# A change to a kernel

A Trainium2 kernel in Tile. Each change is traced through the code before it is run; then its result is given, and at the end why.

## The inputs

From the reference program:

~~~python
D_MODEL = 1024
BATCH = 1
SEQ = 512
DEPTH = 1
N_META = 16
POOL_WIDTH = D_MODEL
POOL_GROUPS = 4
POOL_GROUP_DIM = POOL_WIDTH // POOL_GROUPS
POOL_WINDOWS = (2, 4, 8, 16)
SSM_EXPAND = 2
D_INNER = SSM_EXPAND * D_MODEL
SSM_HEAD_DIM = 64
SSM_HEADS = D_INNER // SSM_HEAD_DIM
SSM_GROUPS = 8
HEADS_PER_GROUP = SSM_HEADS // SSM_GROUPS
D_STATE = 128
CONV_WIDTH = 4
CHUNK = 128
D_XBC = D_INNER + 2 * SSM_GROUPS * D_STATE
D_FF = 4 * D_MODEL
N_BRANCHES = 2
EPS = 1e-5
OFF_POOL = 0
OFF_Z = OFF_POOL + POOL_WIDTH
OFF_XBC = OFF_Z + D_INNER
OFF_DT = OFF_XBC + D_XBC
OFF_GATE = OFF_DT + SSM_HEADS
IN_COLS = OFF_GATE + N_BRANCHES * D_MODEL
kernel_name = "hybrid_pool_ssd_gated_parallel"
_drawn_inputs = setup_inputs
def setup_inputs(seed: int = 0) -> dict:
    key = jax.random.key(seed)
    ks = jax.random.split(key, 24)
    f32 = jnp.float32
    nrm = lambda k, shape, s: jax.random.normal(k, shape, f32) * s
    dt_init = jnp.exp(jax.random.uniform(ks[9], (DEPTH, SSM_HEADS), f32, np.log(1e-3), np.log(1e-1)))
    return {
        "x": nrm(ks[0], (BATCH, SEQ, D_MODEL), 1.0),
        "meta_tokens": nrm(ks[1], (N_META, D_MODEL), 1.0),
        "mix_norm_w": 1.0 + nrm(ks[2], (DEPTH, D_MODEL), 0.02),
        "w_in": nrm(ks[3], (DEPTH, D_MODEL, IN_COLS), D_MODEL ** -0.5),
        "b_gate": nrm(ks[4], (DEPTH, N_BRANCHES * D_MODEL), 0.02),
        "pool_w_group": nrm(ks[5], (DEPTH, POOL_GROUPS, POOL_GROUP_DIM, POOL_GROUP_DIM), POOL_GROUP_DIM ** -0.5),
        "pool_scale": 1.0 + nrm(ks[6], (DEPTH, POOL_WIDTH), 0.02),
        "w_pool_up": nrm(ks[7], (DEPTH, POOL_WIDTH, D_MODEL), POOL_WIDTH ** -0.5),
        "conv_w": nrm(ks[8], (DEPTH, CONV_WIDTH, D_XBC), CONV_WIDTH ** -0.5),
        "conv_b": nrm(ks[10], (DEPTH, D_XBC), 0.02),
        "dt_bias": dt_init + jnp.log(-jnp.expm1(-dt_init)),
        "a_log": jnp.log(jax.random.uniform(ks[11], (DEPTH, SSM_HEADS), f32, 1.0, 16.0)),
        "d_skip": 1.0 + nrm(ks[12], (DEPTH, SSM_HEADS), 0.02),
        "ssd_norm_w": 1.0 + nrm(ks[13], (DEPTH, D_INNER), 0.02),
        "w_ssd_out": nrm(ks[14], (DEPTH, D_INNER, D_MODEL), D_INNER ** -0.5),
        "w_o": nrm(ks[15], (DEPTH, D_MODEL, D_MODEL), D_MODEL ** -0.5),
        "mlp_norm_w": 1.0 + nrm(ks[16], (DEPTH, D_MODEL), 0.02),
        "w_ff1": nrm(ks[17], (DEPTH, D_MODEL, D_FF), D_MODEL ** -0.5),
        "w_ff2": nrm(ks[18], (DEPTH, D_FF, D_MODEL), 0.5 * D_FF ** -0.5),
        "final_norm_w": 1.0 + nrm(ks[19], (D_MODEL,), 0.02),
    }
def setup_inputs(seed=0):
    import zlib
    import numpy as np
    out = dict(_drawn_inputs(seed))
    spreads = {}
    factors = {'mix_norm_w': 3.344,
     'b_gate': 8.0,
     'pool_scale': 6.852,
     'conv_b': 24.968,
     'd_skip': 64.0,
     'ssd_norm_w': 48.392,
     'mlp_norm_w': 16.776,
     'final_norm_w': 8.091}
    for name, (base, spread) in spreads.items():
        noise = np.random.default_rng([zlib.crc32(name.encode()), seed]).standard_normal(out[name].shape)
        drawn = base * np.exp(spread * noise) if base else spread * noise
        out[name] = __import__('jax').numpy.asarray(drawn.astype(out[name].dtype))
    for name, factor in factors.items():
        out[name] = (out[name] * factor).astype(out[name].dtype)
    return out
~~~

## The kernel

This version passes the check below. Parts that the changes do not touch are left out, as marked.

~~~python
from contextlib import ExitStack
import numpy as np
import concourse.bass as bass
from concourse import mybir
from concourse._compat import with_exitstack
from concourse.masks import make_identity
F32 = mybir.dt.float32
F32R = mybir.dt.float32r
AF = mybir.ActivationFunctionType
ALU = mybir.AluOpType
P = 128
D = 1024
SEQ = 512
NM = 16
L = SEQ + NM
HALF = L // 2
NK = D // P
G = 8
R = 4
HEADS = 32
HEAD = 64
DI = 2048
FF = 4096
EPS = 1e-5
WIN = (2, 4, 8, 16)
OFF_Z = 1024
OFF_XBC = 3072
OFF_DT = 7168
OFF_GATE = 7200
V_MIX, V_BG, V_PS, V_CW, V_CB, V_DS, V_SN, V_MN, V_DTB, V_AL = (
# ... lines 31 to 37 stand in the diff
WARM = 9
MQ = 80
@with_exitstack
def kernel_body(ctx: ExitStack, tc, xT, x, w, vec, fnw, out):
    nc = tc.nc
    act, dve, pe, pool = nc.scalar, nc.vector, nc.tensor, nc.gpsimd
    const = ctx.enter_context(tc.tile_pool(name="const", bufs=1, side="left"))
    wp = ctx.enter_context(tc.tile_pool(name="wp", bufs=4, side="left"))
    dram = ctx.enter_context(tc.tile_pool(name="dram", bufs=1, space=bass.MemoryType.DRAM))
    psa = ctx.enter_context(tc.tile_pool(name="psa", bufs=2, space=bass.MemoryType.PSUM))
    psb = ctx.enter_context(tc.tile_pool(name="psb", bufs=4, space=bass.MemoryType.PSUM))
    nblk = [0]
    def block_tiles():
        b = nblk[0]
        nblk[0] += 1
        return (b, wp.tile([P, 1024], F32, tag="raw", name=f"raw{b}", bufs=3),
                wp.tile([P, 1024], F32R, tag="whi", name=f"whi{b}"),
                wp.tile([P, 1024], F32R, tag="wlo", name=f"wlo{b}"))
    def block_part(t, c):
        b, raw, hi, lo = t
        nc.sync.dma_start(raw[:, c], w[b, :, c])
        act.copy(hi[:, c], raw[:, c])
        dve.tensor_tensor(lo[:, c], raw[:, c], hi[:, c].bitcast(F32), op=ALU.subtract)
    ahead = []
    depth = [0]
    def block():
        while len(ahead) <= depth[0]:
            ahead.append(block_tiles())
            block_part(ahead[-1], slice(0, 1024))
        return ahead.pop(0)[2:]
    def units():
        while True:
            hi, lo = block()
            for j in range(NK):
                yield hi[:, j * P : (j + 1) * P], lo[:, j * P : (j + 1) * P]
    def mm3(ps, a, b, first, last):
        (ah, al), (bh, bl) = a, b
        pe.matmul(ps, ah, bh, start=first, stop=False)
        pe.matmul(ps, ah, bl, start=False, stop=False)
        pe.matmul(ps, al, bh, start=False, stop=last)
    ident = const.tile([P, P], F32, name="ident")
    make_identity(nc, ident)
    ones_r = const.tile([P, P], F32R, name="ones_r")
    ones_f = const.tile([P, P], F32, name="ones_f")
    dve.memset(ones_f, 1.0)
    dve.tensor_copy(ones_r, ones_f)
    tri = const.tile([P, P], F32, name="tri")
    pool.affine_select(out=tri, in_=ones_f, compare_op=ALU.is_ge, fill=0.0, base=0,
                       pattern=[[1, P]], channel_multiplier=-1)
    sel = const.tile([P, 2, P], F32, name="sel")
    dve.tensor_copy(sel[:, 0, :], ident[:, P - 1 : P].to_broadcast([P, P]))
    dve.tensor_copy(sel[:, 1, :], ident[:, NM - 1 : NM].to_broadcast([P, P]))
    eps = const.tile([P, 1], F32, name="eps")
    dve.memset(eps, EPS)
    vs = const.tile([P, V_N], F32, name="vs")
    nc.scalar.dma_start(vs, vec)
    def col(off, i, n=P):
        return vs[:n, off + i : off + i + 1]
    dtok = const.tile([P, 2, 4, HEADS], F32, name="dtok")
# ... lines 97 to 102 stand in the diff
    uh = [up.tile([P, 64 + SEQ], F32R, name=f"uh{k}")[:, 64 - NM :] for k in range(NK)]
    ul = [up.tile([P, 64 + SEQ], F32R, name=f"ul{k}")[:, 64 - NM :] for k in range(NK)]
    gc_stack = ExitStack()
    gc = gc_stack.enter_context(tc.tile_pool(name="gc", bufs=2, side="left", reuse_waits="tile"))
    bm = gc.tile([MQ, P], F32R, name="bm", bufs=1)
    xm = gc.tile([MQ, R, HEAD], F32R, name="xm", bufs=1)
    dve.tensor_scalar(bm, ones_f[:MQ], 0.0, None, op0=ALU.mult)
    for i in range(2):
        dve.tensor_scalar(xm[:, 2 * i : 2 * i + 2, :].rearrange("p r d -> p (r d)"), ones_f[:MQ], 0.0, None,
                          op0=ALU.mult)
    m1p = ctx.enter_context(tc.tile_pool(name="m1p", bufs=1, side="right", reuse_waits="tile"))
    m1 = [m1p.tile([P, SEQ], F32, tag=f"m1_{d}", name=f"m1_{d}") for d in range(NK)]
    def psum2(name):
        return psa.tile([P, 1024], F32, tag="mm", name=name)
    def psum1(name):
        return psb.tile([P, 512], F32, tag="s", name=name)
    def proj_step(outs, k, wblk, rhs):
        wh, wl = (t[:, k * P : (k + 1) * P] for t in wblk)
        for o, c in outs:
            pe.matmul(o, wh, rhs[0][k][:, c], start=k == 0, stop=False)
            pe.matmul(o, wh, rhs[1][k][:, c], start=False, stop=False)
        for o, c in outs:
            pe.matmul(o, wl, rhs[0][k][:, c], start=False, stop=k == NK - 1)
    def proj(outs, wblk, rhs):
        for k in range(NK):
            proj_step(outs, k, wblk, rhs)
    def wide(ps, skip=0):
        h = (L - skip) // 2
        runs = [(ps[:, 512 - h : 512], slice(skip, skip + h)),
                (ps[:, 512 : 512 + h], slice(skip + h, L))]
        return runs, ps[:, 512 - h : 512 + h]
    def narrow(ps):
        return [(ps, slice(NM, L))]
    pre_stack = ExitStack()
    pre = pre_stack.enter_context(tc.tile_pool(name="pre", bufs=1, side="right"))
    xt = [pre.tile([P, L], F32, name=f"xt{k}") for k in range(NK)]
    xh = [pre.tile([P, 64 + SEQ], F32R, name=f"xh{k}")[:, 64 - NM :] for k in range(NK)]
    xl = [pre.tile([P, 64 + SEQ], F32R, name=f"xl{k}")[:, 64 - NM :] for k in range(NK)]
    pre.tile([P, 40], F32, name="x_pad")
    rsb = pre.tile([P, L], F32, name="rsb")
    q = pre.tile([P, L], F32, name="q")
    X, U = (xh, xl), (uh, ul)
    H = HEADS
    pdt = [psum1(f"pdt{i}") for i in range(2)]
    dt_runs = [(pdt[0][:, : NM + 256], slice(0, NM + 256)), (pdt[1][:, :256], slice(NM + 256, L))]
    pB = psum2("px0_16")
    runsB, viewB = wide(pB)
    wdt, wB = block_tiles(), block_tiles()
    b, raw, hi, lo = wdt
    nc.sync.dma_start(raw[:, :256], w[b, :, :256])
    spread = lambda t: t.rearrange("p (k c h) -> p k c h", c=4, h=HEADS)
    once = raw[:, :256].rearrange("p (k h) -> p k h", h=HEADS).unsqueeze(2).to_broadcast([P, NK, 4, HEADS])
    for n in range(WARM):
        pe.matmul(pdt[1].rearrange("p (a b) -> p a b", a=4), ones_r,
                  ones_r.unsqueeze(1).to_broadcast([P, 4, P]), start=True, stop=True)
    def x_load(k):
        nc.sync.dma_start(xt[k], xT[:, k, :])
    def x_split(k):
        act.activation(xh[k], xt[k], AF.Copy, scale=col(V_MIX, k))
        dve.scalar_tensor_tensor(xl[k], xt[k], col(V_MIX, k), xh[k].bitcast(F32),
                                 op0=ALU.mult, op1=ALU.subtract)
    x_load(0)
    act.copy(spread(hi)[:, :2], once[:, :2])
    dve.tensor_tensor(spread(lo)[:, :2], once[:, :2], spread(hi)[:, :2].bitcast(F32), op=ALU.subtract)
    x_split(0)
    block_part(wB, slice(0, 256))
    x_load(1)
    proj_step(dt_runs, 0, wdt[2:], X)
    proj_step(runsB, 0, wB[2:], X)
    x_split(1)
    act.copy(spread(hi)[:, 2:], once[:, 2:])
    dve.tensor_tensor(spread(lo)[:, 2:], once[:, 2:], spread(hi)[:, 2:].bitcast(F32), op=ALU.subtract)
    x_load(2)
    block_part(wB, slice(256, 1024))
    proj_step(dt_runs, 1, wdt[2:], X)
    proj_step(runsB, 1, wB[2:], X)
    def square(k):
        if k == 0:
            act.activation(q, xt[k], AF.Square)
        else:
            s = pre.tile([P, L], F32, tag="sq", name=f"sq{k}", bufs=2)
            act.activation(s, xt[k], AF.Square)
            dve.tensor_tensor(q, q, s, op=ALU.add)
    for k in range(2, NK):
# ... lines 187 to 189 left out
        proj_step(dt_runs, k, wdt[2:], X)
        proj_step(runsB, k, wB[2:], X)
        square(k - 2)
    for k in (NK - 2, NK - 1):
        square(k)
    def col_sums(name, qt, n2, tags, bufs=1):
        qh = n2.tile(list(qt.shape), F32R, tag=tags[0], name=f"qh{name}", bufs=bufs)
        ql = n2.tile(list(qt.shape), F32R, tag=tags[1], name=f"ql{name}", bufs=bufs)
        act.copy(qh, qt)
        dve.tensor_tensor(ql, qt, qh.bitcast(F32), op=ALU.subtract)
        return qh, ql
    NT = L // 6
    pn = psum1("pn1")
    for c in range(6):
        pe.matmul(pn[:NT, c : c + 1], q[:, c * NT : (c + 1) * NT], ones_f[:, :1], start=True, stop=True)
    rs = pre.tile([NT, 6], F32, name="rs")
    rsh = pre.tile([NT, 6], F32R, name="rsh")
    rsl = pre.tile([NT, 6], F32R, name="rsl")
    act.activation(rs, pn[:NT, :6], AF.Sqrt, bias=eps[:NT], scale=1.0 / D)
    dve.reciprocal(rs, rs)
    dve.tensor_copy(rsh, rs)
    dve.tensor_tensor(rsl, rs, rsh.bitcast(F32), op=ALU.subtract)
    dg = []
    for t, name in ((rsh, "dgh"), (rsl, "dgl")):
        d = pre.tile([NT, 6, NT], F32R, tag="sq", name=name, bufs=2)
        dve.tensor_tensor(d, ident[:NT, :NT].unsqueeze(1).to_broadcast([NT, 6, NT]),
                          t.bitcast(F32).unsqueeze(2).to_broadcast([NT, 6, NT]), op=ALU.mult)
        dg.append(d)
    for i in range(2):
        pb = psum1(f"pb1_{i}")
        c = slice(3 * i, 3 * i + 3)
        for n in range(2):
            pe.matmul(pb[:, : 3 * NT], ones_r[:NT], dg[n][:, c, :].rearrange("p a b -> p (a b)"),
                      start=n == 0, stop=n == 1)
        act.copy(rsb[:, i * HALF : (i + 1) * HALF], pb[:, :HALF])
    dts = ExitStack()
    dp = dts.enter_context(tc.tile_pool(name="dp", bufs=1, side="right"))
    W = P + NM
# ... lines 228 to 230 left out
    for c in range(4):
        r = slice(c * H, (c + 1) * H)
        src = pdt[0][r, NM + c * P : NM + (c + 1) * P] if c < 2 else pdt[1][r, (c - 2) * P : (c - 1) * P]
        dve.tensor_tensor(v[r, :P], src, rsb[r, NM + c * P : NM + (c + 1) * P], op=ALU.mult)
    dve.tensor_tensor(v[:, P:], pdt[0][:, :NM], rsb[:, :NM], op=ALU.mult)
    act.activation(e, v, AF.Abs, bias=col(V_DTB, 0))
    act.activation(e, e, AF.Exp, scale=-1.0)
    ea = dp.tile([P, 1], F32, name="ea")
    act.activation(ea, col(V_AL, 0), AF.Exp)
    dve.tensor_scalar(s, e, 2.0, None, op0=ALU.add)
# ... lines 241 to 244 left out
    for k in range(6, 0, -1):
        dve.scalar_tensor_tensor(pl, pl, 1.0 / (2 * k + 1), s2, op0=ALU.add, op1=ALU.mult)
    dve.scalar_tensor_tensor(pl, pl, 1.0, s, op0=ALU.add, op1=ALU.mult)
    dve.tensor_scalar(v, v, col(V_DTB, 0), 0.0, op0=ALU.add, op1=ALU.max)
    dve.scalar_tensor_tensor(dt, pl, 2.0, v, op0=ALU.mult, op1=ALU.add)
    dve.tensor_scalar(v, dt, ea, -1.0, op0=ALU.mult, op1=ALU.mult)
    for c in (slice(0, P), slice(P, W)):
        n = c.stop - c.start
        dve.tensor_tensor_scan(acs[:, c], ones_f[:, :n], v[:, c], 0.0, op0=ALU.mult, op1=ALU.add)
    acs_d = dram.tile([H, SEQ], F32, name="acs_d")
    for c in range(4):
        nc.gpsimd.dma_start(acs_d[:, c * P : (c + 1) * P], acs[c * H : (c + 1) * H, :P])
    pt = psum1("pt_dt")
    for j, src in enumerate((dt, acs)):
        pe.transpose(pt[:, j * P : (j + 1) * P], src[:, :P], ident)
        pe.transpose(pt[:NM, 256 + j * H : 256 + (j + 1) * H], src[:H, P:], ident[:H, :H])
    dve.tensor_copy(dtok.rearrange("p a c h -> p (a c h)"), pt[:, :256])
    dve.tensor_copy(dtm.rearrange("p a h -> p (a h)"), pt[:NM, 256 : 256 + 2 * H])
    pq = psum1("pq_dt")
    pe.matmul(pq[:, :128], sel[:, 0, :], dtok[:, 1, :, :].rearrange("p c h -> p (c h)"),
              start=True, stop=True)
    pe.matmul(pq[:NM, 128 : 128 + H], sel[:NM, 1, :NM], dtm[:, 1, :], start=True, stop=True)
    fl = lambda t: t.rearrange("p c h -> p (c h)")
    dve.tensor_tensor(fl(dec), pq[:, :128], fl(dtok[:, 1, :, :]), op=ALU.subtract)
    dve.tensor_tensor(decm, pq[:NM, 128 : 128 + H], dtm[:, 1, :], op=ALU.subtract)
    act.activation(fl(dec), fl(dec), AF.Exp)
# ... lines 271 to 276 stand in the diff
            act.copy(uh[k], xt[k])
            dve.tensor_tensor(ul[k], xt[k], uh[k].bitcast(F32), op=ALU.subtract)
    def conv(dst, src, ct):
        n = dst.shape[-1]
        e = src.shape[-1] - n
        act.activation(dst, src[:, e:], AF.Identity, bias=col(V_CB, ct), scale=col(V_CW, ct * 4 + 3))
        for j in range(1, 4):
# ... lines 284 to 290 stand in the diff
        ct = gc.tile([P, SEQ], F32, tag="ct", name=f"ct{g}")
        zt = gc.tile([P, 2, SEQ], F32, tag="zt", name=f"zt{g}", bufs=1)
        return xc, bt, ct, zt
    def first_raw(name, ps, skip):
        r = pre.tile([P, L - skip], F32, tag="raw0", name=f"raw0_{name}", bufs=4)
# ... lines 296 to 462 stand in the diff
        if first:
# ... lines 464 to 472 stand in the diff
    dts.close()
    pre_stack.close()
    gs = gc_stack.enter_context(tc.tile_pool(name="gs", bufs=1, side="left", reuse_waits="tile"))
    yp = ctx.enter_context(tc.tile_pool(name="yp", bufs=8, side="right", reuse_waits="tile"))
    acc_stack = ExitStack()
    accp = acc_stack.enter_context(tc.tile_pool(name="accp", bufs=1, side="right", reuse_waits="tile"))
    acc = [accp.tile([P, SEQ], F32, tag=f"acc{d}", name=f"acc{d}") for d in range(NK)]
    ys = []
    def ssd_out(d, ps, ks):
        wh, wl = block()
# ... lines 483 to 512 stand in the diff
    gp_stack = ExitStack()
    gtp = gp_stack.enter_context(tc.tile_pool(name="gtp", bufs=2, side="left", reuse_waits="tile"))
    pool_stack = ExitStack()
    gp = pool_stack.enter_context(tc.tile_pool(name="gp", bufs=2, side="left", reuse_waits="tile"))
    wo_stack = ExitStack()
    wop = wo_stack.enter_context(tc.tile_pool(name="wop", bufs=1, side="right", reuse_waits="tile"))
    yps = {}
    def pool_tile(t):
        win = WIN[t // 2]
        ps = psum2(f"pp{t}")
        skip = min(NM - win, NM - 4)
        runs, view = wide(ps, skip)
        proj(runs, block(), U)
        u = gp.tile([P, L], F32, tag="pu", name=f"pu{t}")
        act.copy(u[:, skip:], view)
        s, wdt, lo_ = u, 1, skip
        while wdt < win:
            o = gp.tile([P, L], F32, tag="pw", name=f"pw{t}_{wdt}")
            lo2 = lo_ + wdt
            dve.tensor_tensor(o[:, lo2:], s[:, lo2:], s[:, lo_ : L - wdt], op=ALU.add)
            s, lo_, wdt = o, lo2, 2 * wdt
        dve.scalar_tensor_tensor(s[:, NM:], s[:, NM:], 1.0 / win, u[:, NM:],
                                 op0=ALU.mult, op1=ALU.subtract)
        ph = gp.tile([P, SEQ], F32R, tag="ph", name=f"ph{t}", bufs=3)
        pl_ = gp.tile([P, SEQ], F32R, tag="pl", name=f"pl{t}", bufs=3)
        act.copy(ph, s[:, NM:])
        dve.tensor_tensor(pl_, s[:, NM:], ph.bitcast(F32), op=ALU.subtract)
        return ph, pl_
    def pool_mix(gi, pooled, wgb):
        ps = [psum1(f"pg{gi}_{j}") for j in range(2)]
        wh, wl = wgb
        for j in range(2):
            for k in range(2):
                o = (gi % 2) * 512 + k * 256 + j * P
                mm3(ps[j], (wh[:, o : o + P], wl[:, o : o + P]), pooled[k], k == 0, k == 1)
        for j in range(2):
            t = 2 * gi + j
            h = yp.tile([P, SEQ], F32R, tag="yh", name=f"yph{t}")
            l = yp.tile([P, SEQ], F32R, tag="yl", name=f"ypl{t}")
            act.activation(h, ps[j], AF.Copy, scale=col(V_PS, t))
            dve.scalar_tensor_tensor(l, ps[j], col(V_PS, t), h.bitcast(F32),
                                     op0=ALU.mult, op1=ALU.subtract)
            yps[t] = (h, l)
    def gate_ssd(d):
        ps = psum1(f"pgs{d}")
        proj(narrow(ps), block(), U)
        gt = gtp.tile([P, SEQ], F32, tag="gt", name=f"gs{d}")
        act.activation(gt, ps, AF.Sigmoid, bias=col(V_BG, NK + d))
        return gt
    pend = [pool_tile(2 * POOL_ORDER[0] + i) for i in range(2)]
    un = units()
    for d in range(NK):
        ps = psum2(f"psl{d}")[:, :SEQ]
        for k in (14, 15):
            mm3(ps, next(un), ys[k], k == 14, k == 15)
        dve.tensor_tensor(acc[d], acc[d], ps, op=ALU.add)
    wgb = block()
    for n, gi in enumerate(POOL_ORDER):
        nxt = []
        if n < 3:
            nxt.append(pool_tile(2 * POOL_ORDER[n + 1]))
        if n == 0:
            gate_pool(NK - 1)
        if n == 3:
            gts = [gate_ssd(MERGE[0])]
        if n == 2:
            wgb = block()
        pool_mix(gi, pend, wgb)
        if n < 3:
            nxt.append(pool_tile(2 * POOL_ORDER[n + 1] + 1))
        pend = nxt
    pool_stack.close()
    mg_stack = ExitStack()
    mgp = mg_stack.enter_context(tc.tile_pool(name="mgp", bufs=1, side="right", reuse_waits="tile"))
    T1, T2 = slice(0, 256), slice(256, 512)
    F = {}
    def halves(names, src, hi, lo, cs):
        act.copy(hi[:, cs], src)
        dve.tensor_tensor(lo[:, cs], src, hi[:, cs].bitcast(F32), op=ALU.subtract)
        for n, name in enumerate(names):
            c = slice(cs.start + 256 * n, cs.start + 256 * (n + 1))
            F[name] = (hi[:, c], lo[:, c])
    a1h = [mgp.tile([P, SEQ], F32R, name=f"a1h{i}") for i in range(2)]
    a1l = mgp.tile([P, SEQ], F32R, name="a1l")
    def factor11(k, lo):
        hi = a1h[k // 2][:, 256 * (k % 2) : 256 * (k % 2) + 256]
        halves([("A11", k)], acc[k][:, T1], hi, lo, T1)
    def lows(k):
        if k == 0:
            return [mgp.tile([P, SEQ], F32R, name=f"l0_{i}") for i in range(3)]
        return [p.tile([P, SEQ], F32R, tag=f"{t}{d}", name=f"l{k}_{t}{d}")
                for p, t in ((m1p, "m1_"), (accp, "acc")) for d in (k - 1, k + 3)]
    def factors(d):
# ... lines 606 to 610 left out
        a1, a2 = acc[k], acc[d]
        s12, s43 = m1[k], m1[d]
        dve.tensor_tensor(s12[:, T1], a1[:, T2], a2[:, T2], op=ALU.subtract)
        dve.tensor_tensor(s12[:, T2], s12[:, T1], a1[:, T1], op=ALU.subtract)
        dve.tensor_tensor(s43[:, T1], a2[:, T1], s12[:, T2], op=ALU.add)
        dve.tensor_tensor(s43[:, T2], a1[:, T1], a1[:, T2], op=ALU.subtract)
# ... lines 617 to 619 left out
        for names, t, name, lo in ((("S1", "S2"), s12, "sa", ls[0]), (("A12", "A22"), a2, "a2", ls[1]),
                                   (("S4", "S3"), s43, "sb", ls[2])):
            hi = mgp.tile([P, SEQ], F32R, name=f"{name}h{k}")
            halves([(n, k) for n in names], t, hi, lo, slice(0, SEQ))
    woq = {}
    def wo_load(name, i, pool=wop):
        b = nblk[0]
        nblk[0] += 1
        t = pool.tile([P, 1024], F32, name=f"wo{name}_{i}")
        nc.sync.dma_start(t, w[b])
        woq[name, i] = t
    def split(src):
        hi = wp.tile([P, 1024], F32R, tag="whi", name=f"shi{nsplit[0]}")
# ... lines 633 to 635 left out
        dve.tensor_tensor(lo, src, hi.bitcast(F32), op=ALU.subtract)
# ... lines 637 to 642 left out
    first = []
# ... lines 644 to 650 left out
        ps = psum2(f"pup{d}")[:, :SEQ]
# ... lines 652 to 655 left out
        dve.tensor_tensor(acc[d], acc[d], gts[n], op=ALU.mult)
        dve.tensor_tensor(m1[d], m1[d], ps, op=ALU.mult)
        dve.tensor_tensor(acc[d], acc[d], m1[d], op=ALU.add)
# ... lines 659 to 672 left out
    vh = [yp.tile([P, SEQ], F32R, tag="yh", name=f"vh{k}") for k in range(NK)]
    vl = [yp.tile([P, SEQ], F32R, tag="yl", name=f"vl{k}") for k in range(NK)]
    def wo_prod(ps, name, wts, start, stop, ts=(0, 1)):
# ... lines 676 to 684 left out
    def onto(T, half, pst, op, t=None):
# ... lines 686 to 698 left out
    def turn(pts, T, half, ts=(0, 1)):
        for kk in range(4):
            k = 4 * half + kk
            for t in ts:
                o = (kk % 2) * 256 + t * P
                pe.transpose(pts[kk // 2][:, o : o + P], ht[:, 2 * T + t, k * P : (k + 1) * P], ident)
# ... lines 705 to 739 left out
    pt = banks("ptA")
# ... lines 741 to 747 left out
    pt = [pp[:, :512], pp[:, 512:]]
# ... lines 749 to 754 left out
    pt = banks("ptC")
# ... lines 756 to 767 left out
        ps, wh, wl = p
# ... lines 769 to 833 left out
    def prod(ps, c, seg, wt, first, last, ts=(0, 1)):
        hh, hl = rel[c]
        wh, wl = wt
        for t in ts:
            for p in range(2):
                st = slice(t * P, (t + 1) * P)
# ... lines 840 to 853 left out
    def squares(t, c, n):
        act.activation(junk[:, : c.stop - c.start], ht[:, t, c], AF.Square, accum_out=fs[:, t, n : n + 1])
    outs = {}
    def finish(t, n):
        rt = fa.tile([P, 2], F32, name=f"rt{t}")
        o = outs[t]
        if n == 3:
            dve.tensor_tensor(fs[:, t, 1:2], fs[:, t, 0:1], fs[:, t, 1:2], op=ADD)
        dve.tensor_scalar(rt[:, 0:1], fs[:, t, n - 2 : n - 1], 1.0 / D, be[:, t : t + 1], op0=ALU.mult, op1=ALU.add)
        act.activation(rt[:, 1:2], fs[:, t, n - 1 : n], AF.Sqrt, bias=rt[:, 0:1], scale=1.0 / D)
        rt = rt[:, 1:2]
        dve.reciprocal(rt, rt)
        act.activation(o[:, :384], o[:, :384], AF.Copy, scale=rt)
        nc.scalar.dma_start(out[t * P : (t + 1) * P, :384], o[:, :384])
        dve.tensor_scalar(o[:, 384:], o[:, 384:], rt, None, op0=ALU.mult)
        nc.sync.dma_start(out[t * P : (t + 1) * P, 384:], o[:, 384:])
    order = [(c, f) for c in range(NC) for f in range(4)]
    for _ in range(6):
# ... lines 872 to 913 left out
    for k, half in ((1, 0), (1, 1), (0, 1), (0, 0)):
        wq[k, half] = split(quarter(f"w{k}{half}_"))
    lastp = psum2("last")
    for t in range(4):
        T, st = t // 2, slice((t % 2) * P, (t % 2 + 1) * P)
        n = 0
        for half in range(2):
# ... lines 921 to 944 left out
def _weight_blocks(i):
# ... lines 946 to 964 left out
    def gate(d):
# ... lines 966 to 1011 left out
        for k, half in ((1, 0), (1, 1), (0, 1), (0, 0)):
# ... lines 1013 to 1017 left out
    for _ in range(6):
# ... lines 1019 to 1021 left out
        for _ in range(3 if c > 4 else 4):
# ... lines 1023 to 1035 left out
def kernel(**inputs):
# ... lines 1037 to 1050 left out
    args = [nc.dram_tensor(n, a.shape, mybir.dt.from_np(a.dtype), kind="ExternalInput").ap()
            for n, a in arrays.items()]
    args.append(nc.dram_tensor("out_dram", (SEQ, D), F32, kind="ExternalOutput").ap())
# ... lines 1054 to 1057 left out
~~~

## The check

Each version is built for the chip and then run in the instruction-level simulator with its race detector on. The run must end, and the outputs must be finite and agree with the reference within bounds. A version can fail by a data race, a semaphore race, a deadlock, NaN or inf, wrong values, a read of memory that it has not written, or a refusal by the build. The simulator fills memory that was never written with NaN and refuses most reads of bytes that still belong to an earlier tile. Tile gives a tile its slot at its first write; tiles of one tag take their slots in the order in which the code first writes them, while other ready work may be reordered; a deadlock over slots is found when the kernel is built. The race detector takes semaphore waits and drains, with what follows from them, as order. Queue order serves between TensorE's matmuls and transposes, except in the row-tile case below; on another engine it does not order a compute instruction's write after an earlier compute instruction's read, whatever the distance. It also counts as data races, when nothing orders them, two engines on one PSUM bank and 32-partition quadrant, reads included; two matmuls from different row tiles of one tiling mode into one bank and quadrant; and two Pool instructions in which different Q7 cores both read or both write the same 16 partitions, the cores being counted from each operand's start partition. A wait on an engine's compute instruction covers its earlier compute instructions. Most reads of SBUF or PSUM bytes last written under another tensor's name are refused, padding included.

## Change 1, to the kernel above

~~~diff
--- before.py
+++ after.py
@@ -31,7 +31,7 @@
     0, 8, 24, 32, 160, 192, 208, 224, 232, 233)
 V_N = 234
 GATES_FIRST = 3
-GATE_AT = {1: 3, 2: 4, 3: 5, 5: 6}
+GATE_AT = {1: 3, 2: 4, 3: 5, 6: 6}
 POOL_ORDER = (3, 2, 1, 0)
 MERGE = (0, 4, 1, 5, 2, 6, 3, 7)
 WO_ORDER = [(q, i) for q in ("b11", "b12", "b22") for i in range(2)]
@@ -97,6 +97,7 @@
     dtm = const.tile([NM, 2, HEADS], F32, name="dtm")
     dec = const.tile([P, 4, HEADS], F32, name="dec")
     cdec = const.tile([P, 4, HEADS], F32, name="cdec")
+    nacs = const.tile([P, 4, HEADS], F32, name="nacs")
     decm = const.tile([NM, HEADS], F32, name="decm")
     u_stack = ExitStack()
     up = u_stack.enter_context(tc.tile_pool(name="up", bufs=1, side="left"))
@@ -271,6 +272,7 @@
     act.activation(decm, decm, AF.Exp)
     act.activation(fl(cdec), pq[:, :128], AF.Exp)
     dve.tensor_tensor(decm, dtm[:, 0, :], decm, op=ALU.mult)
+    dve.tensor_scalar(fl(nacs), fl(dtok[:, 1, :, :]), -1.0, None, op0=ALU.mult)
     def norm_u():
         for k in range(NK):
             dve.scalar_tensor_tensor(xt[k], xt[k], col(V_MIX, k), rsb, op0=ALU.mult, op1=ALU.mult)
@@ -284,7 +286,8 @@
             o = max(0, j - e)
             dve.scalar_tensor_tensor(dst[:, o:], src[:, e + o - j : e + n - j],
                                      col(V_CW, ct * 4 + 3 - j), dst[:, o:], op0=ALU.mult, op1=ALU.add)
-        act.activation(dst, dst, AF.Silu)
+    def silu(t):
+        act.activation(t, t, AF.Silu)
     def group_tiles(g):
         xc = gc.tile([P, 2, L], F32, tag="xc", name=f"xc{g}")
         bt = gc.tile([P, L], F32, tag="bt", name=f"bt{g}")
@@ -296,167 +299,158 @@
         act.copy(r, ps)
         dve.tensor_tensor(r, r, rsb[:, skip:], op=ALU.mult)
         return r
-    def group_proj(g, cur, gate=None):
-        first = g == 0
+    def tiles_of(g, cur):
         xc, bt, ct, zt = cur
-        for dst, t, skip in ((bt, 16 + g, 0), (ct, 24 + g, NM - 4), (xc[:, 0, :], 2 * g, 0),
-                             (xc[:, 1, :], 2 * g + 1, 0)):
-            if first and dst is bt:
+        return ((bt, 16 + g, 0), (ct, 24 + g, NM - 4), (xc[:, 0, :], 2 * g, 0), (xc[:, 1, :], 2 * g + 1, 0))
+    def first_group(cur):
+        zt = cur[3]
+        for dst, t, skip in tiles_of(0, cur):
+            if t == 16:
                 view = viewB
             else:
-                runs, view = wide(psum2(f"px{g}_{t}"), skip)
-                proj(runs, block(), X if first else U)
-            conv(dst, first_raw(t, view, skip) if first else view, t)
-            yield
-        if gate is not None:
-            gate_pool(gate)
-            yield
-        ps = psum2(f"pz{g}")
+                runs, view = wide(psum2(f"px0_{t}"), skip)
+                proj(runs, block(), X)
+            conv(dst, first_raw(t, view, skip), t)
+            silu(dst)
+        ps = psum2("pz0")
         for i in range(2):
-            proj(narrow(ps[:, i * SEQ : (i + 1) * SEQ]), block(), X if first else U)
-            if gate is None and i == 0:
-                yield
-        zf = zt.rearrange("p i t -> p (i t)")
-        if first:
-            dve.tensor_tensor(zt, ps.rearrange("p (i t) -> p i t", i=2),
-                              rsb[:, NM:].unsqueeze(1).to_broadcast([P, 2, SEQ]), op=ALU.mult)
-            act.activation(zf, zf, AF.Silu)
-        else:
-            act.activation(zf, ps, AF.Silu)
-        yield
+            proj(narrow(ps[:, i * SEQ : (i + 1) * SEQ]), block(), X)
+        dve.tensor_tensor(zt, ps.rearrange("p (i t) -> p i t", i=2),
+                          rsb[:, NM:].unsqueeze(1).to_broadcast([P, 2, SEQ]), op=ALU.mult)
+        silu(zt.rearrange("p i t -> p (i t)"))
+    def xbc_tile(g, cur, n):
+        dst, t, skip = tiles_of(g, cur)[n]
+        runs, view = wide(psum2(f"px{g}_{t}"), skip)
+        proj(runs, block(), U)
+        return lambda: conv(dst, view, t)
+    def z_half(ps, i):
+        proj(narrow(ps[:, i * SEQ : (i + 1) * SEQ]), block(), U)
     def bc(ap, n):
         return ap.unsqueeze(len(ap.shape)).to_broadcast(list(ap.shape) + [n])
-    def ssd(g, cur):
-        xc, bt, ct, zt = cur
-        hs = slice(R * g, R * g + R)
-        tok = lambda c: slice(NM + c * P, NM + (c + 1) * P)
-        ctok = lambda c: slice(c * P, (c + 1) * P)
-        flat = lambda t: t.rearrange("p r d -> p (r d)")
-        abc = gs.tile([P, R, SEQ], F32, tag="abc", name=f"abc{g}")
-        nc.gpsimd.dma_start(abc, acs_d[hs, :].partition_broadcast(P))
-        xdt = gs.tile([P, 4, R, 64], F32, tag="xdt", name=f"xdt{g}")
-        xdm = gs.tile([NM, R, 64], F32, tag="xdm", name=f"xdm{g}")
-        btok = gs.tile([P, 3, P], F32, tag="btok", name=f"btok{g}")
-        ptb = psum1(f"ptb{g}")
-        for c in range(3):
-            pe.transpose(ptb[:, c * P : (c + 1) * P], bt[:, tok(c)], ident)
-        pe.transpose(ptb[:NM, 3 * P :], bt[:, :NM], ident)
-        act.copy(btok.rearrange("p c n -> p (c n)"), ptb[:, : 3 * P])
-        hi, mid, low = slice(0, NM), slice(32, 32 + NM), slice(64, 64 + NM)
-        pbm = ptb[:NM, 3 * P :]
-        act.copy(bm[hi], pbm)
-        act.copy(bm[mid], pbm)
-        dve.tensor_tensor(bm[low], pbm, bm[hi].bitcast(F32), op=ALU.subtract)
-        pm = psum1(f"ptm{g}")
-        for i in range(2):
-            pe.transpose(pm[:NM, i * P : (i + 1) * P], xc[:, i, :NM], ident)
-        dve.tensor_tensor(xdm, pm[:NM, :256].rearrange("p (r d) -> p r d", r=R),
-                          bc(decm[:, hs], 64), op=ALU.mult)
-        dve.tensor_copy(xm[hi], xdm)
-        dve.tensor_copy(xm[low], xdm)
-        dve.tensor_tensor(xm[mid], xdm, xm[hi].bitcast(F32), op=ALU.subtract)
-        for b in range(2):
-            pt = psum1(f"ptx{g}_{b}")
-            for c in range(2):
-                for i in range(2):
-                    o = c * 256 + i * P
-                    pe.transpose(pt[:, o : o + P], xc[:, i, tok(2 * b + c)], ident)
-            dve.tensor_tensor(xdt[:, 2 * b : 2 * b + 2, :, :],
-                              pt.rearrange("p (c r d) -> p c r d", c=2, r=R),
-                              bc(dtok[:, 0, 2 * b : 2 * b + 2, hs], 64), op=ALU.mult)
-        xdd = gs.tile([P, 3, R, 64], F32, tag="xdd", name=f"xdd{g}")
-        dve.tensor_tensor(xdd, xdt[:, :3, :, :], bc(dec[:, :3, hs], 64), op=ALU.mult)
-        eb = gs.tile([P, 2, SEQ], F32, tag="eb", name=f"eb{g}")
-        ap = abc.rearrange("p (i j) l -> p i j l", j=2)
-        for j in range(2):
-            js = slice(64 * j, 64 * j + 64)
-            act.activation(eb[js, :, :], ap[js, :, j, :], AF.Exp)
-        dm = abc.rearrange("p r (c l) -> p r c l", c=4)
-        for r in range(R):
+    class Scan:
+        def __init__(self, g, cur):
+            self.g, self.cur = g, cur
+            self.hs = slice(R * g, R * g + R)
+            self.abc = gs.tile([P, R, SEQ], F32, tag="abc", name=f"abc{g}")
+            nc.gpsimd.dma_start(self.abc, acs_d[self.hs, :].partition_broadcast(P))
+            self.dm = self.abc.rearrange("p r (c l) -> p r c l", c=4)
+        def turn(self):
+            g, hs = self.g, self.hs
+            xc, bt, ct, zt = self.cur
+            self.xdt = xdt = gs.tile([P, 4, R, 64], F32, tag="xdt", name=f"xdt{g}")
+            xdm = gs.tile([NM, R, 64], F32, tag="xdm", name=f"xdm{g}")
+            self.btok = gs.tile([P, 3, P], F32, tag="btok", name=f"btok{g}")
+            ptb = psum1(f"ptb{g}")
+            for c in range(3):
+                pe.transpose(ptb[:, c * P : (c + 1) * P], bt[:, tok(c)], ident)
+            pe.transpose(ptb[:NM, 3 * P :], bt[:, :NM], ident)
+            hi, mid, low = slice(0, NM), slice(32, 32 + NM), slice(64, 64 + NM)
+            pbm = ptb[:NM, 3 * P :]
+            act.copy(bm[hi], pbm)
+            act.copy(bm[mid], pbm)
+            act.copy(self.btok.rearrange("p c n -> p (c n)"), ptb[:, : 3 * P])
+            dve.tensor_tensor(bm[low], pbm, bm[hi].bitcast(F32), op=ALU.subtract)
+            pm = psum1(f"ptm{g}")
+            for i in range(2):
+                pe.transpose(pm[:NM, i * P : (i + 1) * P], xc[:, i, :NM], ident)
+            dve.tensor_tensor(xdm, pm[:NM, :256].rearrange("p (r d) -> p r d", r=R),
+                              bc(decm[:, hs], 64), op=ALU.mult)
+            dve.tensor_copy(xm[hi], xdm)
+            dve.tensor_copy(xm[low], xdm)
+            dve.tensor_tensor(xm[mid], xdm, xm[hi].bitcast(F32), op=ALU.subtract)
+            for b in range(2):
+                pt = psum1(f"ptx{g}_{b}")
+                for c in range(2):
+                    for i in range(2):
+                        o = c * 256 + i * P
+                        pe.transpose(pt[:, o : o + P], xc[:, i, tok(2 * b + c)], ident)
+                dve.tensor_tensor(xdt[:, 2 * b : 2 * b + 2, :, :],
+                                  pt.rearrange("p (c r d) -> p c r d", c=2, r=R),
+                                  bc(dtok[:, 0, 2 * b : 2 * b + 2, hs], 64), op=ALU.mult)
+            self.xdd = gs.tile([P, 3, R, 64], F32, tag="xdd", name=f"xdd{g}")
+            dve.tensor_tensor(self.xdd, xdt[:, :3, :, :], bc(dec[:, :3, hs], 64), op=ALU.mult)
+        def spread(self):
+            self.eb = gs.tile([P, 2, SEQ], F32, tag="eb", name=f"eb{self.g}")
+            ap = self.abc.rearrange("p (i j) l -> p i j l", j=2)
+            for j in range(2):
+                js = slice(64 * j, 64 * j + 64)
+                act.activation(self.eb[js, :, :], ap[js, :, j, :], AF.Exp)
+        def decays(self, rs):
+            for r in rs:
+                for c in range(4):
+                    a = self.dm[:, r, c, :]
+                    act.activation(a, a, AF.Exp, bias=nacs[:, c, R * self.g + r : R * self.g + r + 1])
+        def states(self):
+            g, hs, btok, xdd = self.g, self.hs, self.btok, self.xdd
+            xc, bt, ct, zt = self.cur
+            pc = psum1(f"pcb{g}")
             for c in range(4):
-                if r < 2:
-                    act.activation(dm[:, r, c, :], dm[:, r, c, :], AF.Relu, scale=-1.0,
-                                   bias=dtok[:, 1, c, R * g + r : R * g + r + 1])
-                else:
-                    dve.tensor_scalar(dm[:, r, c, :], dm[:, r, c, :], dtok[:, 1, c, R * g + r : R * g + r + 1],
-                                      0.0, op0=ALU.subtract, op1=ALU.min)
-        act.activation(abc[:, :2], abc[:, :2], AF.Exp, scale=-1.0)
-        act.activation(abc[:, 2:], abc[:, 2:], AF.Exp)
-        yield
-        pc = psum1(f"pcb{g}")
-        for c in range(4):
-            pe.matmul(pc[:, c * P : (c + 1) * P], bt[:, tok(c)], ct[:, ctok(c)], start=True, stop=True)
-        cbm = gs.tile([P, 4, P], F32, tag="cbm", name=f"cbm{g}")
-        dve.tensor_tensor(cbm, pc.rearrange("p (c l) -> p c l", c=4),
-                          tri.unsqueeze(1).to_broadcast([P, 4, P]), op=ALU.mult)
-        st = [gs.tile([P, R, 64], F32, tag=f"st{c}", name=f"st{c}_{g}") for c in range(4)]
-        pss = [psum1(f"pst{g}_{b}") for b in range(2)]
-        pv = [pss[c // 2][:, (c % 2) * 256 : (c % 2) * 256 + 256] for c in range(4)]
-        pe.matmul(pv[0], bm, flat(xm), start=True, stop=True)
-        for c in range(3):
-            pe.matmul(pv[c + 1], btok[:, c, :], xdd[:, c, :, :].rearrange("p r d -> p (r d)"),
-                      start=True, stop=True)
-        act.copy(flat(st[0]), pv[0])
-        for c in range(3):
-            dve.tensor_tensor(st[c + 1], st[c], bc(cdec[:, c, hs], 64), op=ALU.mult)
-            dve.tensor_tensor(flat(st[c + 1]), flat(st[c + 1]), pv[c + 1], op=ALU.add)
-        dve.tensor_tensor(dm, dm, cbm.unsqueeze(1).to_broadcast([P, R, 4, P]), op=ALU.mult)
-        yield
-        yield
-        yt = gs.tile([P, 2, SEQ], F32, tag="yt", name=f"yt{g}")
-        po = [psum1(f"po{g}_{i}") for i in range(2)]
-        py = [psum1(f"py{g}_{i}") for i in range(2)]
-        for i in range(2):
-            for c in range(4):
-                pe.matmul(po[i][:, c * P : (c + 1) * P],
-                          flat(st[c])[:, i * P : (i + 1) * P], ct[:, ctok(c)], start=True, stop=True)
-        for i in range(2):
-            for c in range(4):
-                for j in range(2):
-                    r = 2 * i + j
-                    pe.matmul(py[i][64 * j : 64 * j + 64, c * P : (c + 1) * P],
-                              xdt[:, c, r, :], dm[:, r, c, :], start=True, stop=True)
-        for i in range(2):
-            y = yt[:, i, :]
-            dve.tensor_tensor(y, po[i], eb[:, i, :], op=ALU.mult)
-            dve.tensor_tensor(y, y, py[i], op=ALU.add)
-            dve.scalar_tensor_tensor(y, xc[:, i, NM:], col(V_DS, 2 * g + i), y,
-                                     op0=ALU.mult, op1=ALU.add)
+                pe.matmul(pc[:, c * P : (c + 1) * P], bt[:, tok(c)], ct[:, ctok(c)], start=True, stop=True)
+            self.cbm = gs.tile([P, 4, P], F32, tag="cbm", name=f"cbm{g}")
+            dve.tensor_tensor(self.cbm, pc.rearrange("p (c l) -> p c l", c=4),
+                              tri.unsqueeze(1).to_broadcast([P, 4, P]), op=ALU.mult)
+            self.st = st = [gs.tile([P, R, 64], F32, tag=f"st{c}", name=f"st{c}_{g}") for c in range(4)]
+            pss = [psum1(f"pst{g}_{b}") for b in range(2)]
+            pv = [pss[c // 2][:, (c % 2) * 256 : (c % 2) * 256 + 256] for c in range(4)]
+            pe.matmul(pv[0], bm, flat(xm), start=True, stop=True)
+            for c in range(3):
+                pe.matmul(pv[c + 1], btok[:, c, :], xdd[:, c, :, :].rearrange("p r d -> p (r d)"),
+                          start=True, stop=True)
+            act.copy(flat(st[0]), pv[0])
+            for c in range(3):
+                dve.tensor_tensor(st[c + 1], st[c], bc(cdec[:, c, hs], 64), op=ALU.mult)
+                dve.tensor_tensor(flat(st[c + 1]), flat(st[c + 1]), pv[c + 1], op=ALU.add)
+        def scores(self, i):
+            d = self.abc[:, 2 * i : 2 * i + 2, :]
+            dve.scalar_tensor_tensor(d, d, 1.0, self.cbm.rearrange("p c l -> p (c l)").unsqueeze(1)
+                                     .to_broadcast([P, 2, SEQ]), op0=ALU.min, op1=ALU.mult)
+        def outputs(self):
+            g, st, ct = self.g, self.st, self.cur[2]
+            self.yt = gs.tile([P, 2, SEQ], F32, tag="yt", name=f"yt{g}")
+            self.po = [psum1(f"po{g}_{i}") for i in range(2)]
+            self.py = [psum1(f"py{g}_{i}") for i in range(2)]
+            for i in range(2):
+                for c in range(4):
+                    pe.matmul(self.po[i][:, c * P : (c + 1) * P],
+                              flat(st[c])[:, i * P : (i + 1) * P], ct[:, ctok(c)], start=True, stop=True)
+            for i in range(2):
+                for c in range(4):
+                    for j in range(2):
+                        r = 2 * i + j
+                        pe.matmul(self.py[i][64 * j : 64 * j + 64, c * P : (c + 1) * P],
+                                  self.xdt[:, c, r, :], self.dm[:, r, c, :], start=True, stop=True)
+        def gather(self, i):
+            xc, zt = self.cur[0], self.cur[3]
+            y = self.yt[:, i, :]
+            dve.tensor_tensor(y, self.po[i], self.eb[:, i, :], op=ALU.mult)
+            dve.tensor_tensor(y, y, self.py[i], op=ALU.add)
+            dve.scalar_tensor_tensor(y, xc[:, i, NM:], col(V_DS, 2 * self.g + i), y, op0=ALU.mult, op1=ALU.add)
             dve.tensor_tensor(y, y, zt[:, i, :], op=ALU.mult)
-            if i == 0:
-                yield
-        sq = gs.tile([P, 2, SEQ], F32, tag="eb", name=f"sqg{g}")
-        act.activation(sq, yt, AF.Square)
-        dve.tensor_tensor(sq[:, 0, :], sq[:, 0, :], sq[:, 1, :], op=ALU.add)
-        qh, ql = col_sums(f"g{g}", sq[:, 0, :], gs, ("qh", "ql"))
-        yield
-        pn = psum1(f"png{g}")
-        pe.matmul(pn, ones_r, qh, start=True, stop=False)
-        pe.matmul(pn, ones_r, ql, start=False, stop=True)
-        rs = gs.tile([P, SEQ], F32, tag="cbm", name=f"rs{g}")
-        act.activation(rs, pn, AF.Ln, bias=eps, scale=1.0 / 256)
-        act.activation(rs, rs, AF.Exp, scale=-0.5)
-        yield
-        for i in range(2):
-            y = yt[:, i, :]
-            dve.scalar_tensor_tensor(y, y, col(V_SN, 2 * g + i), rs, op0=ALU.mult, op1=ALU.mult)
-            yh = yp.tile([P, SEQ], F32R, tag="yh", name=f"yh{g}_{i}")
-            yl = yp.tile([P, SEQ], F32R, tag="yl", name=f"yl{g}_{i}")
-            act.copy(yh, y)
-            dve.tensor_tensor(yl, y, yh.bitcast(F32), op=ALU.subtract)
-            ys.append((yh, yl))
-        yield
-    def weave(a, b, counts):
-        end = object()
-        for _, n in zip(a, counts):
-            while n and b:
-                if next(b[0], end) is end:
-                    b.pop(0)
-                else:
-                    n -= 1
-        for rest in [a] + b:
-            for _ in rest:
-                pass
+        def squares(self):
+            sq = gs.tile([P, 2, SEQ], F32, tag="eb", name=f"sqg{self.g}")
+            act.activation(sq, self.yt, AF.Square)
+            dve.tensor_tensor(sq[:, 0, :], sq[:, 0, :], sq[:, 1, :], op=ALU.add)
+            self.q = col_sums(f"g{self.g}", sq[:, 0, :], gs, ("qh", "ql"))
+        def norm(self):
+            self.pn = psum1(f"png{self.g}")
+            for n in range(2):
+                pe.matmul(self.pn, ones_r, self.q[n], start=n == 0, stop=n == 1)
+        def root(self):
+            self.rs = gs.tile([P, SEQ], F32, tag="cbm", name=f"rs{self.g}")
+            act.activation(self.rs, self.pn, AF.Ln, bias=eps, scale=1.0 / 256)
+            act.activation(self.rs, self.rs, AF.Exp, scale=-0.5)
+        def finish(self):
+            for i in range(2):
+                y = self.yt[:, i, :]
+                dve.scalar_tensor_tensor(y, y, col(V_SN, 2 * self.g + i), self.rs, op0=ALU.mult, op1=ALU.mult)
+                yh = yp.tile([P, SEQ], F32R, tag="yh", name=f"yh{self.g}_{i}")
+                yl = yp.tile([P, SEQ], F32R, tag="yl", name=f"yl{self.g}_{i}")
+                act.copy(yh, y)
+                dve.tensor_tensor(yl, y, yh.bitcast(F32), op=ALU.subtract)
+                ys.append((yh, yl))
+    tok = lambda c: slice(NM + c * P, NM + (c + 1) * P)
+    ctok = lambda c: slice(c * P, (c + 1) * P)
+    flat = lambda t: t.rearrange("p r d -> p (r d)")
     def gate_pool(d, first=False):
         ps = psum2(f"pgp{d}")[:, :SEQ]
         proj(narrow(ps), block(), X if first else U)
@@ -464,9 +458,7 @@
             dve.tensor_tensor(m1[d], ps, rsb[:, NM:], op=ALU.mult)
         act.activation(m1[d], m1[d] if first else ps, AF.Sigmoid, bias=col(V_BG, d))
     cur = group_tiles(0)
-    gp0 = group_proj(0, cur)
-    for _ in gp0:
-        pass
+    first_group(cur)
     for d in range(GATES_FIRST):
         gate_pool(d, True)
     norm_u()
@@ -483,30 +475,109 @@
         for n, k in enumerate(ks):
             c = slice(n * P, (n + 1) * P)
             mm3(ps, (wh[:, c], wl[:, c]), ys[k], n == 0, n == len(ks) - 1)
-    def out_half():
-        for dd in range(4):
-            ps = psum2(f"pso{dd}")
-            for i in range(2):
-                ssd_out(2 * dd + i, ps[:, i * SEQ : (i + 1) * SEQ], range(8))
-                act.copy(acc[2 * dd + i], ps[:, i * SEQ : (i + 1) * SEQ])
-                yield
-    def out_part():
-        un = units()
-        for d in range(NK):
-            ps = psum2(f"psp{d}")[:, :SEQ]
-            for k in range(8, 14):
-                mm3(ps, next(un), ys[k], k == 8, k == 13)
-            dve.tensor_tensor(acc[d], acc[d], ps, op=ALU.add)
-            yield
-    STEPS = {3: (1, 1, 1, 1, 1, 1, 0), 4: (2, 2, 2, 2, 2, 4, 0), 7: (2, 2, 0, 2, 1, 1, 0)}
+    half = {}
+    def out_half(d):
+        if d % 2 == 0:
+            half[0] = psum2(f"pso{d}")
+        ps = half[0][:, (d % 2) * SEQ : (d % 2 + 1) * SEQ]
+        ssd_out(d, ps, range(8))
+        act.copy(acc[d], ps)
+    part = units()
+    def out_part(d):
+        ps = psum2(f"psp{d}")[:, :SEQ]
+        for k in range(8, 14):
+            mm3(ps, next(part), ys[k], k == 8, k == 13)
+        dve.tensor_tensor(acc[d], acc[d], ps, op=ALU.add)
     depth[0] = 2
-    with tc.manual_schedule(engines={mybir.EngineType.PE}):
+    late = None
+    with tc.manual_schedule(engines={mybir.EngineType.PE, mybir.EngineType.Activation, mybir.EngineType.DVE}):
         for g in range(G):
-            nxt = group_tiles(g + 1) if g + 1 < G else None
-            fill = [group_proj(g + 1, nxt, GATE_AT.get(g))] if nxt else [out_part()]
-            if g == 4:
-                fill = [out_half()] + fill
-            weave(ssd(g, cur), fill, STEPS.get(g, (1, 1, 1, 1, 2, 0, 0)))
+            sc = Scan(g, cur)
+            last = g + 1 == G
+            if not last:
+                nxt = group_tiles(g + 1)
+                tile_ = lambda n: xbc_tile(g + 1, nxt, n)
+            sc.turn()
+            if last or g == 4:
+                step = out_part if last else out_half
+                step(0)
+                sc.decays((0,))
+                sc.states()
+                step(1)
+                sc.decays((1, 2))
+                step(2)
+                sc.decays((3,))
+                sc.spread()
+                sc.scores(0)
+                sc.scores(1)
+                sc.outputs()
+                step(3)
+                sc.gather(0)
+                step(4)
+                sc.gather(1)
+                sc.squares()
+                step(5)
+                step(6)
+                sc.norm()
+                step(7)
+                sc.root()
+                sc.finish()
+                if last:
+                    break
+                convs = tile_(0)
+                convs()
+                tile_(1)()
+                tile_(2)()
+                tile_(3)()
+            else:
+                after = tile_(0)
+                if late is not None:
+                    late.root()
+                    late.finish()
+                    late = None
+                sc.decays((0,))
+                after()
+                sc.states()
+                after = tile_(1)
+                sc.decays((1, 2))
+                after()
+                after = tile_(2)
+                sc.decays((3,))
+                sc.spread()
+                sc.scores(0)
+                sc.scores(1)
+                after()
+                sc.outputs()
+                after = tile_(3)
+                sc.gather(0)
+                sc.gather(1)
+                after()
+            gate = GATE_AT.get(g)
+            xc, bt, ct, zt = nxt
+            silus = lambda: [silu(t) for t in (bt, ct, xc.rearrange("p i t -> p (i t)"))]
+            ps = None
+            if gate is not None:
+                pg = psum2(f"pgp{gate}")[:, :SEQ]
+                proj(narrow(pg), block(), U)
+                sc.squares()
+                sc.norm()
+                ps = psum2(f"pz{g + 1}")
+                z_half(ps, 0)
+                sc.root()
+                sc.finish()
+                act.activation(m1[gate], pg, AF.Sigmoid, bias=col(V_BG, gate))
+                silus()
+            else:
+                ps = psum2(f"pz{g + 1}")
+                z_half(ps, 0)
+                if g != 4:
+                    sc.squares()
+                    late = sc
+                silus()
+                if g != 4:
+                    sc.norm()
+            z_half(ps, 1)
+            act.activation(zt.rearrange("p i t -> p (i t)"), ps, AF.Silu)
             cur = nxt
     depth[0] = 0
     gc_stack.close()
~~~

### Trace

1. Hunks in order.
 - `GATE_AT`: key 5 becomes 6.
 - `nacs`: new const tile [P, 4, 32] fp32 (512 bytes per partition), written on DVE as -1 times `dtok[:, 1]`.
 - `conv` loses its Silu; `silu(t)` is separate.
 - `group_proj` becomes `first_group`, `xbc_tile` and `z_half`; the psa tag "mm" is used as before.
 - The generator `ssd` becomes class `Scan`: same gs tags (abc, xdt, xdm, btok, xdd, eb, cbm, st, yt, qh, ql) and psb tag "s". The clamp before the exponential goes; `ALU.min` with 1.0 is applied after it.
 - `weave` and `STEPS` go; the loop over `g` is written out, and `manual_schedule` now covers PE, Activation and DVE.

2. `nacs`: is it written before it is read, and legal? `dve.tensor_scalar(fl(nacs), fl(dtok[:, 1, :, :]), -1.0, ...)` follows the `dtok` copy and covers all 128 columns. `decays` reads `nacs[:, c, 4g+r : 4g+r+1]`, a [128, 1] fp32 SBUF bias. For g=7, r=3 the index is 31, inside 32. Legal and written.

3. Does block consumption keep its order? Old g=4 with counts (2,2,2,2,2,4,0) drained `out_half` first, then bt, ct, x0, x1, z0, z1. New g=4 runs `step(0)` to `step(7)`, then tiles 0 to 3, then z. Old gated groups took the gate between x1 and z0, and so does the new code. The move of gate 6 from g=5 to g=6 must also appear in `_weight_blocks`, whose deciding lines are left out; nothing printed contradicts it.

4. Are the `ys` present when used? g=0 is ungated, so `late = sc`, finished in g=1 after `tile_(0)`. Groups 1, 2 and 3 are gated and finish in place, so 8 entries exist at g=4. g=4 finishes in place (10). g=5 is late and is finished in g=6 (12); g=6 finishes itself (14). At g=7 `out_part` reads 8 to 13. All present, in order.

5. PSUM slots under fixed order. psa: in a plain group, tiles 0 to 3 alternate A, B, A, B. Each `after()` comes before the slot's next writer: tile 2's `after()` precedes `pg` on A, and tile 3's precedes `pz` on B. Closed.
 psb with `late`: png of g=0 is still unread when the turn of g=1 writes ptb, ptm, ptx0 and ptx1. With 4 slots, could ptx1 wait for png? Its reader is the Ln in `late.root()`. The ACT instructions before it are the ptb copies, which need only earlier PE and DVE work, and one weight copy issued in `tile_(0)`, whose whi slot was last used by a block consumed before the turn. ACT therefore reaches the Ln and png is released, so png cannot hold ptx1 up for good. No cycle is seen.

6. gs tags with one buffer. `rs` takes "cbm" after `scores` has read `cbm`; `cbm` of the next group is written in `states`, after `late.finish()` has read `rs`. `sqg` takes "eb" after both `gather` calls. `yt` of the next group is first written in `gather(0)`, after `late.finish()`. Those close.

7. `abc` is edited in place, so the order of its readers matters. In the old code the exponential `act.activation(eb[js, :, :], ap[js, :, j, :], AF.Exp)` came before any write through `dm`, so `eb` was exp(acs_l).
 In the new class `self.dm = self.abc.rearrange("p r (c l) -> p r c l", c=4)` is a view of `abc`, and `decays` does `act.activation(a, a, AF.Exp, bias=nacs[...])` on `a = self.dm[:, r, c, :]`, overwriting it.
 `spread` then reads `ap = self.abc.rearrange("p (i j) l -> p i j l", j=2)`, the same bytes. When is it called? In the plain branch: `decays((0,))`, `decays((1, 2))`, `decays((3,))`, `spread()`, `scores(0)`. In the g=4 and g=7 branch: the same relative order. All four rows are overwritten in every group before `spread`. Both are ACT instructions and ACT is in the manually scheduled set; Tile also tracks the write-then-read dependency, which makes the order certain rather than racy.

8. What does `eb` hold then? For partition p and column l of chunk c, `abc` holds exp(acs_l - acs_p), and `eb` becomes exp of that, for rows r = 2i+j on partitions 64j to 64j+63. Where l ≥ p the difference is at most 0, so `eb` lies between 1 and e instead of being exp(acs_l): already wrong. Where l < p the difference is positive. `acs` is the running sum of -dt·A within a chunk, with A drawn from 1 to 16.

9. How large does it get? `mix_norm_w` is scaled by 3.344 and `w_in` has spread D^-0.5, so the raw dt has a spread near 3.3 on a bias between about -7 and -2. Softplus of that averages a few tenths for many heads. With A near 8 and up to 127 tokens the difference reaches hundreds. Trip g=0, r=1, c=0, p=127, l=0: the sum of 127 terms. exp already overflows fp32 past about 88.7, and the second exponential overflows once the difference passes about 4.5, which is met in ordinary heads.

10. Does the later clamp hide this? `scores` applies `op0=ALU.min` with 1.0 and then the masked `cbm`; an inf becomes 1, and times the zero of `tri` gives 0. So the score path would survive. `eb` has no clamp: `gather` does `dve.tensor_tensor(y, self.po[i], self.eb[:, i, :], op=ALU.mult)`, giving plus or minus inf, or NaN where `po` is 0. `squares` then gives inf and `col_sums` subtracts inf from inf, which is NaN. `norm` sums it over all partitions with `ones_r`, and `root` and `finish` carry it into `ys`, hence into `acc` and the output.

11. Remaining places. `silus` runs on bt, ct and the whole xc after all four convs, and `turn` of the next group reads after it. The operand of `scores` [P, 2, 512] against `cbm` broadcast to [P, 2, 512] matches. The zt tile is written after both `gather` calls of the current group. `outputs` reads `dm` after both `scores` calls. Nothing more is found.

12. Weighing. The stale-input fault of step 7 is certain on every schedule: `spread` exponentiates decays instead of cumulative sums. Since those decays are unclamped, the first observable effect is non-finite numbers, in `abc` itself and then in `eb`, reaching the output through the group norm. Finite wrong values would be the result only if no difference passed about 4.5, which the input scales exclude. The forecast is inf or NaN.

Verdict before the run: it produces NaN or inf (chance of passing: 3 in 100).

### Result

The version produced NaN or inf.

~~~text
NonfiniteError: dt.float32@abc0_824_set:[[2048, 128], [1, 128]]_acted has 4829 nonfinite elements, 29.473876953125%
~~~

## Trying a fix

Steps 9 and 12 foresaw this: `abc0` is the g=0 `abc`, and 4829 of the 128 x 128 elements of one `decays` output overflowed. The repair must bound that exponent beforehand and, for step 7, call `spread` before `decays` overwrites `abc`.

~~~diff
--- before.py
+++ after.py
@@ -380,5 +380,7 @@
                 for c in range(4):
                     a = self.dm[:, r, c, :]
-                    act.activation(a, a, AF.Exp, bias=nacs[:, c, R * self.g + r : R * self.g + r + 1])
+                    h = slice(R * self.g + r, R * self.g + r + 1)
+                    dve.tensor_scalar(a, a, dtok[:, 1, c, h], None, op0=ALU.min)
+                    act.activation(a, a, AF.Exp, bias=nacs[:, c, h])
         def states(self):
             g, hs, btok, xdd = self.g, self.hs, self.btok, self.xdd
@@ -502,4 +504,5 @@
                 step = out_part if last else out_half
                 step(0)
+                sc.spread()
                 sc.decays((0,))
                 sc.states()
@@ -508,5 +511,4 @@
                 step(2)
                 sc.decays((3,))
-                sc.spread()
                 sc.scores(0)
                 sc.scores(1)
@@ -536,4 +538,5 @@
                     late.finish()
                     late = None
+                sc.spread()
                 sc.decays((0,))
                 after()
@@ -544,5 +547,4 @@
                 after = tile_(2)
                 sc.decays((3,))
-                sc.spread()
                 sc.scores(0)
                 sc.scores(1)
~~~

The minimum of acs_l and acs_p, less acs_p, is at most 0, so every decay is at most 1; `spread` reads the untouched sums, which are not positive. `eb` is first written after the previous `sqg` has been read, so no slot cycle is seen. The new DVE-to-ACT hand-overs wait only on earlier instructions. No tile is added. The remaining risk is a later fault hidden so far, such as block order in `_weight_blocks`. Chance of passing: 84 in 100.

The patched version passed the check.

The pass confirms finite decays and an `eb` taken from unexponentiated sums; it was not run on a chip. It cures both faults and keeps the per-slice biased Exp on ACT. It gives up having `decays` on ACT alone: 16 extra DVE instructions per group now precede the Exps. The clamp and the moved `spread` were not tested apart. `ALU.min` in `scores` is now redundant and could go. The forecast's remark on `_weight_blocks` was a guess at left-out lines.

## Why change 1 failed

The deciding rule comes from the message: an activation output that is not finite is refused where it is written, so a minimum in `scores` comes too late, whatever it would have cleaned up.

Before the change, rows 0 and 1 passed through Relu and rows 2 and 3 through a subtraction with `ALU.min` against 0.0, each before its Exp. `eb` was taken ahead of both.

A chip would be harmed (not run). The upper clamp and `tri` would clean the scores, but `eb` multiplies `po` unclamped, so the outputs are wrong whatever overflow yields.

The trace in hindsight. Step 9 decided it: the first exponential already overflows.

Step 12 ranks wrongly. It puts "The stale-input fault of step 7" first and calls nonfinite values in `abc` its effect. `abc` overflows inside `decays`, before `spread` runs, and would do so with `spread` in the right place. The cause of the message was thus reached but placed second.

Recounted and sound: exp(4.5) is about 90, above 88.7; the `ys` counts 8, 10, 12 and 14; 512 bytes for `nacs`; index 31.

Step 9's dt averages are estimates. The failing run settles that the exponent overflows for some pairs; its stop in `abc0` tests nothing later. Step 3 leans on the left-out `_weight_blocks`. The patched version keeps the block and psum order and passed, which supports steps 3 to 6.

To carry over. When a clamp is moved from before an exponential to after it, evaluate the exponent on the masked half too. When a tile is edited in place, check that every reader of the old contents still comes before the edit.
